# A change to a kernel

A Trainium2 kernel in raw Bass. Each change is traced through the code before it is run; then its result is given, and at the end why.

## The inputs

From the reference program:

~~~python
D_MODEL = 1024
BATCH = 1
SEQ = 1024
DEPTH = 2
GRID_W = 64
CTX_LEN = 256
MIX_WIDTH = D_MODEL
F_GROUPS = 4
F_CH = MIX_WIDTH // 2 // F_GROUPS
F_WIDTH = F_GROUPS * F_CH
H_DIFF = 4
DH = MIX_WIDTH // 2 // H_DIFF // 2
DV = 2 * DH
QK_WIDTH = H_DIFF * 2 * DH
ATT_WIDTH = H_DIFF * DV
F0 = 0
Q0 = F0 + F_WIDTH
K0 = Q0 + QK_WIDTH
V0 = K0 + QK_WIDTH
G0 = V0 + ATT_WIDTH
EVEN_IN = G0 + MIX_WIDTH
CONV_WIDTH = MIX_WIDTH
CONV_K = 3
ODD_IN = 4 * CONV_WIDTH
N_EVEN = (DEPTH + 1) // 2
N_ODD = DEPTH // 2
ROPE_BASE = 10000.0
Q_BLOCK = 128
EPS = 1e-6
ATTN_SCALE = DH ** -0.5
DEPTH_2 = 1
D_RG = D_MODEL
RG_BLOCK_W = 256
RG_BLOCKS = D_RG // RG_BLOCK_W
CONV_W = 4
RG_C = 8.0
HG_EXPAND = 128
HG_HEADS = D_MODEL // HG_EXPAND
HG_DK = HG_EXPAND
HG_DV = D_MODEL // HG_HEADS
HG_CHUNK = 32
F_MIN = 1e-30
D_FF = 4 * D_MODEL
NORM_EPS = 1e-6
SPLIT_SIZES = (D_RG, D_RG, HG_HEADS * HG_DK, HG_HEADS * HG_DK, HG_HEADS * HG_DV, HG_HEADS * HG_DV, D_MODEL, D_MODEL)
def setup_inputs(seed=0):
    out = dict(first_inputs(seed))
    for name, value in second_inputs(seed + 1).items():
        if name != "x":
            out[name + "_2"] = value
    return out
def setup_inputs(seed=0):
    import zlib
    import numpy as np
    out = dict(_drawn_inputs(seed))
    spreads = {}
    factors = {'even_q_norm': 8.0,
     'even_k_norm': 8.0,
     'even_lambda_q1': 8.0,
     'even_lambda_q2': 3.228,
     'even_subln': 6.681,
     'norm_mix_2': 7.257,
     'b_r_2': 45.131,
     'b_i_2': 35.306,
     'hg_norm_2': 24.88,
     'norm_mlp_2': 18.59,
     'norm_final_2': 7.419,
     'conv_b_2': 6.322}
    for name, (base, spread) in spreads.items():
        noise = np.random.default_rng([zlib.crc32(name.encode()), seed]).standard_normal(out[name].shape)
        drawn = base * np.exp(spread * noise) if base else spread * noise
        out[name] = __import__('jax').numpy.asarray(drawn.astype(out[name].dtype))
    for name, factor in factors.items():
        out[name] = (out[name] * factor).astype(out[name].dtype)
    return out
~~~

## The kernel

This version passes the check below. Parts that the changes do not touch are left out, as marked.

~~~python
import concourse.bass as bass
from concourse import mybir
import numpy as np
F32 = mybir.dt.float32
F32R = mybir.dt.float32r
I32 = mybir.dt.int32
ALU = mybir.AluOpType
ACT = mybir.ActivationFunctionType
AX = mybir.AxisListType
P = 128
D = 1024
N = 1024
NC = 256
NK = NC + N
KT = D // P
NT = N // P
GRID_W = 64
GROUPS = 4
HEADS = 4
DH = 64
HG_HEADS = 8
LEVELS = 7
EPS = 1e-6
LAM_INIT = 0.8 - 0.6 * float(np.exp(-0.3 * 0))
SCALE = DH ** -0.5
F_MIN = 1e-30
RG_C = 8.0
# ... lines 28 to 33 left out
HALF_ROWS = ("even_q_norm", "even_k_norm")
LAMBDAS = ("even_lambda_q1", "even_lambda_k1", "even_lambda_q2", "even_lambda_k2")
def columns_of(params):
    at, out = 0, {}
    for name, rows in params:
        out[name] = at
        at += rows
    return out, at
COL1, N1 = columns_of(PARAMS1)
COL2, N2 = columns_of(PARAMS2)
PHASES = [("four", 4), ("q", 4), ("k", 4), ("v", 4), ("g", 8), ("eo", 8), ("oi", 32), ("oo", 8),
          ("rg", 32), ("hg", 40), ("ho", 8), ("mlp", 64)]
BASE = {}
# ... lines 47 to 50 left out
UNITS = _at
def shape_tables():
    ident = np.eye(P, dtype=np.float32)
# ... lines 54 to 61 left out
    row = np.arange(256)
# ... lines 63 to 73 left out
    for lev in range(LEVELS):
        L = 1 << lev
        t = [x for x in range(P) if (x // L) % 2 == 1]
        for j, tt in enumerate(t):
# ... lines 78 to 82 left out
def build(nc, I, out_dram, x_scratch):
    names = {}
    def sem(name):
        if name not in names:
            names[name] = nc.alloc_semaphore(name)
        return names[name]
    base = 16512
    def at(name, offset, shape, dt=F32):
        return nc.alloc_sbuf_tensor_at(name, [P] + list(shape), dt, offset=base + offset)
    KB = 1024
# ... lines 93 to 99 left out
    ident, ones, blocks = basic[:, 0:P], basic[:, P:2 * P], basic[:, 2 * P:3 * P]
# ... lines 101 to 103 left out
    M = at("M", c0 + 2560, [48, 2])
# ... lines 105 to 110 left out
    ZERO = Dv[:, 24:32]
    LB = Dv[:, 32:40]
    OMLB = Dv[:, 40:48]
    SPL = Dv[:, 48:56]
    EPSC = Dv[:, 56:57]
    NLAM = Dv[:, 57:58]
    SUBG = Dv[:, 58:59]
    NSPL = Dv[:, 64:72]
    y0 = 92 * KB
    x0 = y0 + 32 * KB
    t0 = x0 + 32 * KB
    Y = at("Y", y0, [KT, N])
    X = at("X", x0, [KT, N])
# ... lines 124 to 139 left out
    chan = at("chan", t0 + 34 * KB, [2 * P])
    qT = at("qT", x0, [HEADS, N])
    kT = at("kT", x0 + 16 * KB, [HEADS, NK])
    vT = at("vT", x0 + 36 * KB, [10, 4 * P])
    s0 = x0 + 56 * KB
    qsq = at("qsq", s0, [NK])
    qR = at("qR", s0 + 5 * KB, [NK])
    rope = at("rope", y0 + 16 * KB, [2, N])
    qz = at("qz", y0 + 24 * KB, [N])
    qraw = at("qraw", x0 + 48 * KB, [2, N])
    kraw = at("kraw", x0 + 46 * KB, [2, NK])
    qzs = at("qzs", y0 + 28 * KB, [N])
    prob = at("prob", 0, [2, 2, NK])
    probT = at("probT", 20 * KB, [2, 10, P])
    qs = at("qs", 30 * KB, [2, 2, P])
    acol = at("acol", 32 * KB, [2, 16])
    ocol = at("ocol", 33 * KB, [96])
    obig = at("obig", 34 * KB, [32, 2 * DH])
    osq = at("osq", 50 * KB, [32 // 4, 2 * DH])
    osc = at("osc", 54 * KB, [2, 4, P])
    cgs = at("cgs", t0, [N])
    up = at("up", t0 + 4 * KB, [N + 2])
    cv = at("cv", t0 + 9 * KB, [N])
    sg = at("sg", t0 + 13 * KB, [N])
    cv2 = at("cv2", t0 + 17 * KB, [N])
    xp = at("xp", t0, [N + 3])
    xc = at("xc", t0 + 5 * KB, [2, N])
    xch = at("xch", t0 + 13 * KB, [2, N], F32R)
    mixg = at("mixg", t0 + 13 * KB, [2, N])
    xcl = at("xcl", t0 + 21 * KB, [2, N], F32R)
    gel = at("gel", t0 + 29 * KB, [2, N])
    ra = at("ra", t0 + 37 * KB, [2, N])
# ... lines 172 to 189 left out
    PS = nc.alloc_psum_tensor("PS", [P, 4096], F32)
    def acc(s):
        return PS[:, s * 1024:(s + 1) * 1024]
    def bank(b, n=512, off=0):
        return PS[:, b * 512 + off:b * 512 + off + n]
    w_loaded = [sem("w_loaded0"), sem("w_loaded1")]
# ... lines 196 to 199 left out
    def got(eng, i, n, b):
        eng.wait_ge(acc_ready, i * n + (b + 3))
    NORM = {"nx": 0, "nc": 1, "n1": 2, "n2": 3, "n3": 4, "n4": 5}
    SPLIT = {"eo": 0, "oo": 1, "ho": 2, "mlp": 3}
    def evacuated(eng, i, n, b):
        eng.wait_ge(acc_free[b % 2], i * (n // 2) + (b // 2 + 2))
    phase_end = sem("phase_end")
    met = {"pe": 0, "act": 0, "dve": 0}
    def rendezvous(name, eng):
        met[name] += 1
        eng.drain().then_inc(phase_end, 1)
        eng.wait_ge(phase_end, 3 * met[name])
    nW = I
    def mat(ap):
        return ap.rearrange("(k p) m -> p k m", p=P)
# ... lines 215 to 223 left out
    def sp_program(sp):
        def unit_from(u, slot, dst, src):
            need = sp.snap(u + 1)
            sp.wait_ge(sem("rows_cleared"), 1)
            sp.wait_ge(lo_ready, need)
            sp.dma_start(dst, src).then_inc(w_loaded[slot], 16)
        def units(phase, n_iter, cols, m):
            n = len(cols)
            with sp.Fori(1, n_iter + 1) as i:
                for j, (off, step) in enumerate(cols):
                    col = sp.snap(i * step + (off - step))
                    unit_from(i * n + (BASE[phase] + j - n), j % 2, Wraw[:, j % 2, :, :], m[:, :, bass.ds(col, P)])
# ... lines 236 to 250 left out
        for t in range(NT + 2):
            sp.wait_ge(sem("xs_free"), t + 1)
            sp.dma_start(xs[:, t % 2, :], xr[:, t, :] if t < NT else cr[:, t - NT, :]).then_inc(sem(f"xs_loaded{t % 2}"), 16)
            if t < 4:
                sp.dma_start(adaW[:, t, :, :], ada[:, 0, :, t * 256:(t + 1) * 256]).then_inc(sem(f"ada_loaded{t}"), 16)
        with sp.Fori(1, 6) as i:
            layer = sp.snap(i // 3)
            for s in range(4):
                col = sp.snap((i % 3) * 1024 + s * 256)
                sp.wait_ge(sem("rows_cleared"), 1)
                sp.wait_ge(sem("ada_free"), i * 4 + (s + 1))
                sp.dma_start(adaW[:, s, :, :], ada[:, bass.ds(layer, 1), :, bass.ds(col, 256)].rearrange(
                    "p l k m -> p (l k) m")).then_inc(sem(f"ada_loaded{s}"), 16)
# ... lines 264 to 296 left out
        for t in range(NT):
            sp.wait_ge(sem("os_ready"), t + 1)
            sp.dma_start(orow[:, t, :], os_[:, t % 2, :]).then_inc(sem(f"stored{t % 2}"), 16)
        sp.wait_ge(sem("stored0"), 16 * (NT // 2))
        sp.wait_ge(sem("stored1"), 16 * (NT // 2))
    n_params = sum(2 if n in HALF_ROWS else 1 for n, _ in PARAMS1 + PARAMS2)
    def pool_program(pool):
        def split(u, slot, tiles=KT):
            pool.wait_ge(hi_ready, u + 1)
            pool.tensor_tensor(Wlo[:, slot, 0:tiles, :], Wraw[:, slot, 0:tiles, :],
                               Whi[:, slot, 0:tiles, :].bitcast(F32), ALU.subtract).then_inc(lo_ready, 1)
        def splits(a, b):
            with pool.Fori(0, (b - a) // 2) as i:
                for s in range(2):
                    split(i * 2 + (a + s), (a + s) % 2)
        pool.sem_inc(lo_ready, 2)
        splits(0, BASE["eo"])
        pool.wait_ge(phase_end, 2 * 3)
        pool.memset(qs[:, :, :, :], 0.0)
        pool.drain()
        with pool.Fori(0, 16) as j:
            for s in range(2):
                h, c = pool.snap(j // 4), pool.snap((j % 4) * 256 + s * 128)
                pool.wait_ge(sem("s_psum"), j * 4 + (2 * s + 2))
                for m in range(2):
                    r = slice(64 * m, 64 * m + 64)
                    pool.tensor_copy(qs[r, s, m, :].rearrange("p (a n) -> p a n", a=1), qT[r, bass.ds(h, 1), bass.ds(c, P)]).then_inc(sem("qs_ready"), 1)
                    pool.drain()
        splits(BASE["eo"], BASE["rg"])
        with pool.Fori(0, 4) as i:
            for j in range(8):
                split(i * 8 + (BASE["rg"] + j), j % 2, 4 if j in (4, 5) else KT)
        splits(BASE["hg"], UNITS)
    gate = lambda l: 24 * l + 16
    COPY, IDN, SQRT, SQUARE = ACT.Copy, ACT.Identity, ACT.Sqrt, ACT.Square
    def act_program(act):
        def split(u, slot, load, tiles=KT):
            act.wait_ge(w_loaded[slot], load)
            act.wait_ge(acc_ready, u + 1)
            act.activation(Whi[:, slot, 0:tiles, :], Wraw[:, slot, 0:tiles, :], COPY).then_inc(hi_ready, 1)
        def split_next(i, n, b, tiles=KT):
            b += 1
            if b < UNITS:
                split(i * n + b, b % 2, i * (8 * n) + 16 * (b // 2 + 1), tiles)
        def norm(tag, src, n, tiles_hi, shift, b0, squares=True):
            for k in range(KT if squares else 0):
                act.wait_ge(sem("sq_free"), KT * NORM[tag] + k + 1)
                act.activation(sq[:, k % 2, 0:n], src[:, k, 0:n], SQUARE).then_inc(sem("sq_ready"), 1)
            act.wait_ge(sem("sq_free"), KT * (NORM[tag] + 1) + 2)
            act.activation(Rn[:, 0:n], bank(b0, n), SQRT, bias=EPSC, scale=1.0 / D).then_inc(sem("rms_root"), 1)
            if tiles_hi is None:
                return
            for k in range(KT):
                act.wait_ge(sem("scaled"), KT * NORM[tag] + k + 1)
                act.activation(tiles_hi[:, k, 0:n], tn[:, k % 2, 0:n], IDN, bias=shift(k)).then_inc(sem("norm_hi"), 1)
        def square(i, n, b, k, s, tag):
            evacuated(act, i, n, b)
            act.wait_ge(sem("sq_free"), k + (KT * NORM[tag] + 1))
            act.activation((sq2 if tag == "n4" else sq)[:, s, :], X[:, k, :], SQUARE).then_inc(sem("sq_ready"), 1)
        def split_y(tag):
            for k in range(KT):
                act.activation(Hh[:, k, :], Y[:, k, :], COPY).then_inc(sem("y_hi"), 1)
        act.wait_ge(sem("p1_ready"), 1)
        act.activation(cs[:, :, 0], P1[:, COL1["c"]:COL1["c"] + 8], ACT.Silu).then_inc(sem("cs_ready"), 1)
        act.activation(cs[:, :, 1], P1[:, COL1["c_ctx"]:COL1["c_ctx"] + 8], ACT.Silu).then_inc(sem("cs_ready"), 1)
        act.wait_ge(sem("lb_shifted"), 1)
        act.activation(small[:, 0:8], small[:, 0:8], ACT.Exp).then_inc(sem("lb_exp"), 1)
        act.wait_ge(sem("lam_abs"), 1)
        act.activation(small[:, 32:40], small[:, 24:32], ACT.Exp, scale=-1.0).then_inc(sem("lam_exp"), 1)
        for t in range(NT + 2):
            act.wait_ge(sem("xt_ready"), t + 1)
            dst = X[:, :, t * P:(t + 1) * P] if t < NT else Xc[:, :, (t - NT) * P:(t - NT + 1) * P]
            act.activation(dst, acc(t % 2).rearrange("p (k n) -> p k n", k=KT), COPY).then_inc(sem("xt_free"), 1)
        act.drain()
        act.dma_start(x_scratch, X[:, :, :].rearrange("p k n -> p (k n)")).then_inc(sem("x_saved"), 16)
        act.wait_ge(sem("lamsum"), 1)
        act.activation(small[:, 8:10], bank(7, 2), ACT.Exp).then_inc(sem("lamexp"), 1)
        norm("nx", X, N, Hh, lambda k: M[:, k, 0:1], 4)
        norm("nc", Xc, NC, Hch, lambda k: M[:, k, 1:2], 6)
# ... lines 376 to 380 left out
        def uf_out(g):
            split_next(0, 2, BASE["four"] + g)
            got(act, 0, 2, BASE["four"] + g)
            if g >= 2:
                act.wait_ge(sem("chan_psum"), g - 1)
            act.activation(uf[:, g % 2, :], acc(g % 2), COPY).then_inc(acc_free[g % 2], 1)
        def fold_copy(g):
            act.wait_ge(sem("chan_psum"), g + 1)
            act.activation(Zf[:, g % 2, 0:2, :, :, :].rearrange("p a h c n -> p (a h c n)"), bank(6, N), COPY).then_inc(sem("hi_copied"), 1)
        def fourier_out(g):
            act.wait_ge(sem("fourier_psum"), g + 1)
            act.activation(Y[:, g, :].rearrange("p (n a) -> p a n", a=4), bank(6, N).rearrange("p (a n) -> p a n", a=4),
                           COPY).then_inc(sem("fourier_out"), 1)
        def qk_square(c):
            u = BASE["q"] + c
# ... lines 396 to 403 left out
            if c >= 4:
                act.activation(kraw[:, c % 2, N:NK], bank(6, NC), COPY).then_inc(sem("ctx_free"), 1)
            act.activation((qraw if c < 4 else kraw)[:, c % 2, 0:N], acc(u % 2), COPY).then_inc(acc_free[u % 2], 1)
        def qk_root(c):
            act.wait_ge(sem("qssq"), c + 1)
            act.wait_ge(sem("qR_free"), c + 1)
            act.activation(qR[:, 0:N], bank(4, N), SQRT, bias=EPSC, scale=1.0 / DH)
            if c >= 4:
                act.activation(qR[:, N:NK], bank(7, NC), SQRT, bias=EPSC, scale=1.0 / DH)
            act.drain().then_inc(sem("qroot"), 1)
        def v_copy(c):
            u = BASE["v"] + c
            split_next(0, 2, u)
            got(act, 0, 2, u)
            if c:
                act.wait_ge(sem("v_psum"), c)
            act.activation(qsq[:, 0:N], acc(u % 2), COPY)
            act.activation(qsq[:, N:NK], bank(6, NC), COPY)
            act.drain().then_inc(acc_free[u % 2], 1)
# ... lines 423 to 445 left out
        with act.Fori(0, 2) as i:
            for s in range(2):
                split_next(i, 2, BASE["g"] + s)
                got(act, i, 2, BASE["g"] + s)
                act.wait_ge(sem("sg_free"), i * 2 + (s + 1))
                act.activation((qsq, qR)[s][:, 0:N], acc(s), ACT.Silu).then_inc(acc_free[s], 1)
        with act.Fori(0, 2) as i:
            for s in range(2):
                split_next(i, 2, BASE["g"] + 4 + s)
                got(act, i, 2, BASE["g"] + 4 + s)
                act.activation(Y[:, i * 2 + (4 + s), :], acc(s), ACT.Silu).then_inc(acc_free[s], 1)
        rendezvous("act", act)
        def exps(i, s, m):
            if m == 0:
                act.wait_ge(sem("o_psum"), i + (s + 1))
            act.wait_ge(sem("negmax"), i * 2 + (2 * s + m + 1))
            act.activation(prob[:, s, m, :], PS[:, 1536 * m:1536 * m + NK], ACT.Exp, bias=acol[:, s, 2 + m:3 + m],
                           scale=SCALE, accum_out=acol[:, s, 4 + m:5 + m]).then_inc(sem("exp_ready"), 1)
        def weights_out(i, s, g):
            n = 4 if g < 2 else 2
            act.wait_ge(sem("pt_psum"), i * 3 + (3 * s + g + 1))
            act.activation(probT[:, s, 4 * g:4 * g + n, :], bank(6 + g % 2, n * P).rearrange("p (t n) -> p t n", n=P),
                           COPY).then_inc(sem("pt_ready"), 1)
        def output_out(i, s):
            act.wait_ge(sem("o_psum"), i + (s + 3))
            act.activation(obig[:, i + s, :], bank(7, P), IDN, scale=acol[:, s, 6:7]).then_inc(sem("o_ready"), 1)
        def tile_pair(i, s, back):
            weights_out(back, 1 - s, 0)
            weights_out(back, 1 - s, 1)
            exps(i, s, 0)
            weights_out(back, 1 - s, 2)
            exps(i, s, 1)
            output_out(back, 1 - s)
        exps(0, 0, 0)
        exps(0, 0, 1)
        with act.Fori(0, 15) as j:
            tile_pair(j * 2, 1, j * 2)
            tile_pair(j * 2 + 2, 0, j * 2)
        tile_pair(30, 1, 30)
        for g in range(3):
            weights_out(30, 1, g)
        output_out(30, 1)
        act.wait_ge(sem("ossq"), 1)
        act.activation(ocol[:, 32:64], ocol[:, 0:32], SQRT, bias=EPSC, scale=1.0 / (2 * DH)).then_inc(sem("oroot"), 1)
        rendezvous("act", act)
        act.dma_start(X[:, :, :].rearrange("p k n -> p (k n)"), x_scratch).then_inc(sem("x_back"), 16)
        split_y("eo")
        with act.Fori(0, 4) as i:
            for s in range(2):
                split_next(i, 2, BASE["eo"] + s)
                square(i, 2, BASE["eo"] + s, i * 2 + s, s, "n1")
        norm("n1", X, N, Hh, lambda k: M[:, 24 + k, 0:1], 4, squares=False)
        with act.Fori(0, 8) as i:
            b = BASE["oi"]
            split_next(i, 4, b)
            got(act, i, 4, b)
            act.wait_ge(sem("cgs_free"), i + 1)
            act.activation(cgs[:, :], acc(0), COPY).then_inc(acc_free[0], 1)
            split_next(i, 4, b + 1)
            split_next(i, 4, b + 2)
# ... lines 506 to 516 left out
        with act.Fori(0, 4) as i:
            b = BASE["rg"]
            for m in range(2):
                split_next(i, 8, b + m)
                got(act, i, 8, b + m)
                act.wait_ge(sem("xp_free"), i * 2 + (m + 1))
                act.activation(xp[:, 3:3 + N], acc(m), COPY).then_inc(acc_free[m], 1)
                act.wait_ge(sem("xc_ready"), i * 2 + (m + 1))
                act.activation(xch[:, m, :], xc[:, m, :], COPY).then_inc(sem("xch_ready"), 1)
            for m in range(2):
                split_next(i, 8, b + 2 + m, 4 if m == 1 else KT)
# ... lines 528 to 531 left out
            got(act, i, 8, b + 4)
            act.activation(ra[:, 1, :], bank(4, N), ACT.Sigmoid, bias=P2[:, bass.ds(i * 2 + (COL2["b_r_2"] + 1), 1)]).then_inc(sem("rg_psum_read"), 1)
            act.activation(ra[:, 0, :], acc(0), ACT.Sigmoid, bias=P2[:, bass.ds(i * 2 + COL2["b_r_2"], 1)]).then_inc(acc_free[0], 1)
            split_next(i, 8, b + 5)
            got(act, i, 8, b + 5)
            act.activation(Y[:, i * 2 + 1, :], bank(6, N), ACT.Sigmoid, bias=P2[:, bass.ds(i * 2 + (COL2["b_i_2"] + 1), 1)]).then_inc(sem("rg_psum_read"), 1)
            act.activation(Y[:, i * 2, :], acc(1), ACT.Sigmoid, bias=P2[:, bass.ds(i * 2 + COL2["b_i_2"], 1)]).then_inc(acc_free[1], 1)
            split_next(i, 8, b + 6)
            for m in range(2):
# ... lines 541 to 543 left out
                act.drain()
                act.activation(ra[:, m, :], ra[:, m, :], ACT.Exp, scale=SPL[:, bass.ds(i * 2 + m, 1)]).then_inc(sem("a_ready"), 1)
                act.wait_ge(sem("w_ready"), i * 2 + (m + 1))
                act.activation(ru[:, :], xp[:, 3:3 + N], SQRT).then_inc(sem("root_ready"), 1)
# ... lines 548 to 554 left out
        with act.Fori(0, 4) as i:
            for s in range(2):
# ... lines 557 to 563 left out
                act.activation(hF[:, :], acc((b + 1) % 2), ACT.Sigmoid)
                act.activation(hk[:, :], acc((b + 1) % 2), ACT.Sigmoid, scale=-1.0).then_inc(acc_free[(b + 1) % 2], 1)
                split_next(i, 10, b + 2)
                got(act, i, 10, b + 2)
                act.activation(ho[:, :], acc(b % 2), COPY).then_inc(acc_free[b % 2], 1)
                act.wait_ge(sem("vt_psum"), i * 2 + (s + 1))
                act.activation(hvt[:, :], bank(6, N), COPY).then_inc(sem("vt_ready"), 1)
                split_next(i, 10, b + 3)
                got(act, i, 10, b + 3)
                act.activation(hg[:, :], acc((b + 1) % 2), ACT.Silu).then_inc(acc_free[(b + 1) % 2], 1)
                split_next(i, 10, b + 4)
                act.wait_ge(sem("kt_psum"), i * 2 + (s + 1))
                act.activation(hkt[:, :], bank(6, N), COPY).then_inc(sem("kt_ready"), 1)
                got(act, i, 10, b + 4)
                act.activation(hm[:, :], acc(b % 2), ACT.Sigmoid).then_inc(acc_free[b % 2], 1)
                act.wait_ge(sem("ho_psum"), i * 2 + (s + 1))
                act.activation(hk[:, :], bank(4, N), SQUARE).then_inc(sem("hosq"), 1)
                act.wait_ge(sem("hossq"), i * 2 + (s + 1))
                act.activation(hF[:, :], bank(6, N), SQRT, bias=EPSC, scale=1.0 / P).then_inc(sem("horoot"), 1)
        rendezvous("act", act)
        split_y("ho")
# ... lines 585 to 589 left out
        def mlp_chunk(c, last):
            for k in range(8):
# ... lines 592 to 595 left out
                act.wait_ge(sem("usq_ready"), c * 8 + (k + 1))
                act.activation(Uh[:, k, :], sq2[:, k % 2, :], COPY).then_inc(sem("uh_ready"), 1)
            for k in range(8):
                if not (last and k == 7):
# ... lines 600 to 606 left out
        for t in range(NT):
            act.wait_ge(sem("out_psum"), t + 1)
            if t >= 2:
                act.wait_ge(sem(f"stored{t % 2}"), 16 * (t // 2))
            act.activation(os_[:, t % 2, :], acc(t % 2), COPY).then_inc(sem("os_ready"), 1)
    def dve_program(dve):
        stt, tt, ts = dve.scalar_tensor_tensor, dve.tensor_tensor, dve.tensor_scalar
# ... lines 614 to 628 left out
        def split_y(tag):
            for k in range(KT):
                dve.wait_ge(sem("y_hi"), KT * SPLIT[tag] + k + 1)
                tt(Hl[:, k, :], Y[:, k, :], Hh[:, k, :].bitcast(F32), ALU.subtract).then_inc(sem("y_lo"), 1)
        def residual(tag, layer):
            with dve.Fori(0, 4) as i:
                for s in range(2):
                    got(dve, i, 2, BASE[tag] + s)
                    k = i * 2 + s
                    if layer is None:
                        tt(X[:, k, :], X[:, k, :], acc(s), ALU.add).then_inc(acc_free[s], 1)
                    else:
                        stt(X[:, k, :], acc(s), M[:, i * 2 + (gate(layer) + s), 0:1], X[:, k, :], ALU.mult,
                            ALU.add).then_inc(acc_free[s], 1)
            dve.drain()
# ... lines 644 to 698 left out
        with dve.Fori(0, 6) as i:
            for s in range(4):
                dve.wait_ge(sem("ada_psum"), i * 4 + (s + 1))
                dve.tensor_copy(mrow[0:2, bass.ds(i * 1024 + s * 256, 256)], bank(4 + s, 256)[0:2]).then_inc(sem("m_ready"), 1)
        dve.wait_ge(sem("m_psum"), 1)
        bias = P1[:, COL1["ada_b"]:COL1["ada_b"] + 48].rearrange("p (a b) -> p a b", b=1).to_broadcast([P, 48, 2])
# ... lines 705 to 712 left out
        dve.drain()
        dve.wait_ge(sem("xt_free"), NT + 2 + 2)
        norm("nx", X, N, Hh, Hl, lambda k: A0[:, k:k + 1], lambda k: M[:, k, 0:1])
        norm("nc", Xc, NC, Hch, Hcl, lambda k: A0c[:, k:k + 1], lambda k: M[:, k, 1:2])
        dve.wait_ge(sem("x_saved"), 16)
        rendezvous("dve", dve)
        for g in range(GROUPS):
            lo = bank(4, N).rearrange("p (a h c n) -> p a h c n", a=2, h=2, c=2)
            Z = Zf[:, g % 2, :, :, :, :]
# ... lines 722 to 753 left out
        with dve.Fori(0, 2) as i:
            for s in range(2):
                h = dve.snap(i * 256 + s * 128)
                dve.wait_ge(sem("v_psum"), i * 2 + (s + 1))
                dve.tensor_copy(vT[:, 2:10, bass.ds(h, P)], bank(4, N).rearrange("p (t v) -> p t v", v=P))
                dve.tensor_copy(vT[:, 0:2, bass.ds(h, P)], bank(7, 2 * P).rearrange("p (t v) -> p t v", v=P))
                dve.drain().then_inc(sem("v_out"), 1)
        with dve.Fori(0, 2) as i:
            for s in range(2):
                evacuated(dve, i, 2, BASE["g"] + s)
                tt(Y[:, i * 2 + s, :], Y[:, i * 2 + s, :], (qsq, qR)[s][:, 0:N], ALU.mult).then_inc(sem("sg_free"), 1)
        rendezvous("dve", dve)
        def front(i, s):
            for m in range(2):
                dve.wait_ge(sem("s_psum"), i * 2 + (2 * s + m + 5))
                dve.reduce_max(acol[:, s, m:m + 1], PS[:, 1536 * m:1536 * m + NK], AX.X)
                dve.drain()
                ts(acol[:, s, 2 + m:3 + m], acol[:, s, m:m + 1], -SCALE, None, ALU.mult).then_inc(sem("negmax"), 1)
        def combine(i, s):
            dve.wait_ge(sem("exp_ready"), i * 2 + (2 * s + 2))
            dve.reciprocal(acol[:, s, 6:8], acol[:, s, 4:6])
            dve.drain()
            stt(acol[:, s, 8:9], acol[:, s, 4:5], acol[:, s, 7:8], NLAM, ALU.mult, ALU.mult)
            dve.drain()
            stt(prob[:, s, 0, :], prob[:, s, 1, :], acol[:, s, 8:9], prob[:, s, 0, :], ALU.mult, ALU.add).then_inc(sem("weights_ready"), 1)
        front(0, 0)
        combine(0, 0)
        with dve.Fori(0, 15) as j:
            for s in (1, 0):
                front(j * 2 + (0 if s else 2), s)
                combine(j * 2 + (0 if s else 2), s)
        front(30, 1)
        combine(30, 1)
        dve.wait_ge(sem("o_ready"), 32)
        for q in range(4):
            o8 = obig[:, 8 * q:8 * q + 8, :]
            tt(osq[:, :, :], o8, o8, ALU.mult)
            dve.drain()
            dve.tensor_reduce(ocol[:, 8 * q:8 * q + 8], osq[:, :, :], AX.X, ALU.add)
            dve.drain()
        dve.drain().then_inc(sem("ossq"), 1)
        dve.wait_ge(sem("oroot"), 1)
        dve.reciprocal(ocol[:, 64:96], ocol[:, 32:64])
        dve.drain()
        for b in range(8):
            dve.wait_ge(sem("osc_free"), b + 1)
            tt(osc[:, b % 2, :, :], obig[:, 4 * b:4 * b + 4, :],
               ocol[:, 64 + 4 * b:68 + 4 * b].rearrange("p (a b) -> p a b", b=1).to_broadcast([P, 4, P]), ALU.mult).then_inc(sem("osc_ready"), 1)
            dve.wait_ge(sem("oT_psum"), b + 1)
            yv = Y[:, 4 + b // 2, (b % 2) * 512:(b % 2) * 512 + 512]
            stt(yv, bank(6 + b % 2), SUBG, yv, ALU.mult, ALU.mult).then_inc(sem("oT_free"), 1)
        rendezvous("dve", dve)
        split_y("eo")
# ... lines 807 to 837 left out
        with dve.Fori(0, 4) as i:
# ... lines 839 to 852 left out
            for m in range(2):
# ... lines 854 to 860 left out
                dve.drain()
                stt(tmp, tmp, 1.0, ru[:, :], ALU.add, ALU.mult).then_inc(sem("w_ready"), 1)
                dve.wait_ge(sem("root_ready"), i * 2 + (m + 1))
                tt(yf, yf, ru[:, :], ALU.mult).then_inc(sem("ru_free"), 1)
# ... lines 865 to 874 left out
        def level_scores(i, s, lev):
            L = 1 << lev
            dve.wait_ge(sem("mk_loaded"), 16)
            dve.wait_ge(sem("level_psum"), i * 14 + (7 * s + lev + 1))
            dve.copy_predicated(hP[:, :].rearrange("p (c b two l) -> p c b two l", c=8, two=2, l=L)[:, :, :, 1, :],
                                mk[:, lev:lev + 1, :].to_broadcast([P, 8, 64]).rearrange("p c (b l) -> p c b l", l=L),
                                bank(4 + lev % 2).rearrange("p (c b l) -> p c b l", c=8, l=L)).then_inc(sem("level_read"), 1)
        dve.wait_ge(sem("mk_loaded"), 16)
        with dve.Fori(0, 4) as i:
            for s in range(2):
# ... lines 885 to 889 left out
                ts(hF[:, :], hF[:, :], omlb, lb, ALU.mult, ALU.add)
                ts(hk[:, :], hk[:, :], omlb, None, ALU.mult).then_inc(sem("hk_ready"), 1)
                dve.drain()
                ts(hF[:, :], hF[:, :], F_MIN, None, ALU.max)
                for lev in range(LEVELS):
                    L = 1 << lev
# ... lines 896 to 942 left out
        with dve.Fori(0, 4) as c:
# ... lines 944 to 951 left out
            for k in range(8):
                got(dve, c, 16, BASE["mlp"] + 8 + k)
                tt(X[:, k, :], X[:, k, :], acc(k % 2), ALU.add).then_inc(acc_free[k % 2], 1)
            dve.drain()
        dve.drain()
        norm("n4", X, N, None, None, lambda k: P2[:, COL2["norm_final_2"] + k:COL2["norm_final_2"] + k + 1], None)
    def pe_program(pe):
        mm = pe.matmul
        def products(i, n, b, rhs, start=0, kt=KT, first=False):
            hi, lo = rhs
            slot = b % 2
# ... lines 963 to 973 left out
            last.then_inc(acc_ready, 1)
        def unit(i, n, b, rhs=(Hh, Hl), first=False):
            products(i, n, b, rhs, first=first)
        def norm_sum(tag, n, b0, k, s, start=False, stop=False):
            ring = sq2 if tag == "n4" else sq
            pe.wait_ge(sem("sq_ready"), k + (KT * NORM[tag] + 1))
            for c in range(0, n, 512):
                w = min(512, n - c)
                ins = mm(PS[:, b0 * 512 + c:b0 * 512 + c + w], ones, ring[:, s, c:c + w], start=start, stop=stop)
            ins.then_inc(sem("sq_free"), 1)
        def norm_sums(tag, n, b0):
            for k in range(KT):
                norm_sum(tag, n, b0, k, k % 2, k == 0, k == KT - 1)
        def h_tile(tag):
            return lambda k: pe.wait_ge(sem("norm_lo"), KT * NORM[tag] + k + 1)
        for name, n in (("xs_free", 2), ("ada_free", 4), ("xt_free", 2), ("s_psum", 4), ("o_psum", 2), ("osc_free", 2),
                        ("z_free", 2), ("sq_free", 2)):
            pe.sem_inc(sem(name), n)
        pe.sem_inc(acc_ready, 2)
        pe.sem_inc(acc_free[0], 1)
        pe.sem_inc(acc_free[1], 1)
        pe.wait_ge(sem("const_loaded"), 16)
        pe.wait_ge(sem("params_loaded"), 16 * n_params)
        pe.transpose(bank(6, N1), rows[0:N1, 0, :], ident[0:N1, 0:N1])
        pe.transpose(bank(6, N2, 128), rows[0:N2, 1, :], ident[0:N2, 0:N2]).then_inc(sem("p_psum"), 1)
        for t in range(NT + 2):
            pe.wait_ge(sem(f"xs_loaded{t % 2}"), 16 * (t // 2 + 1))
            pe.wait_ge(sem("xt_free"), t + 1)
            for k in range(KT):
                ins = pe.transpose(acc(t % 2)[:, k * P:(k + 1) * P], xs[:, t % 2, k * P:(k + 1) * P], ident)
            ins.then_inc(sem("xt_ready"), 1)
            pe.drain().then_inc(sem("xs_free"), 1)
        pe.wait_ge(sem("cs_ready"), 2)
        pe.wait_ge(sem("lamprod"), 1)
        with pe.Fori(0, 6) as i:
            for s in range(4):
# ... lines 1010 to 1013 left out
                ins.then_inc(sem("ada_psum"), 1)
                pe.drain().then_inc(sem("ada_free"), 1)
        pe.wait_ge(sem("m_ready"), 24 + 4)
        pe.wait_ge(sem("xt_free"), NT + 2 + 2)
        for k in range(48):
            ins = pe.transpose(bank(0, 2, 2 * k), mrow[0:2, k * P:(k + 1) * P], ident[0:2, 0:2])
        ins.then_inc(sem("m_psum"), 1)
        mm(bank(7, 2), ones[0:64, :], small[0:64, 16:18], start=True, stop=True).then_inc(sem("lamsum"), 1)
        norm_sums("nx", N, 4)
        norm_sums("nc", NC, 6)
        rendezvous("pe", pe)
        pe.wait_ge(sem("chan_loaded"), 16)
        def half(u, h):
            slot = u % 2
            if h == 0:
                pe.wait_ge(lo_ready, u + 3)
                pe.wait_ge(acc_free[slot], u // 2 + 1)
            c = slice(h * 512, h * 512 + 512)
            out = acc(slot)[:, c]
            for k in range(KT):
                mm(out, Whi[:, slot, k, :], Hh[:, k, c], start=(k == 0), stop=False)
                mm(out, Whi[:, slot, k, :], Hl[:, k, c], start=False, stop=False)
                last = mm(out, Wlo[:, slot, k, :], Hh[:, k, c], start=False, stop=(k == KT - 1))
            return last
        def chan_dft(g):
            pe.wait_ge(acc_free[g % 2], g // 2 + 2)
            if g:
                pe.wait_ge(sem("fold_done"), g)
                pe.wait_ge(sem("hi_copied"), g)
            if g >= 2:
                pe.wait_ge(sem("fourier_out"), g - 1)
            for t in range(NT):
                ins = mm(bank(4 + t // 2, 256, (t % 2) * 256), uf[:, g % 2, t * P:(t + 1) * P], chan[:, :], start=True, stop=True)
            ins.then_inc(sem("chan_psum"), 1)
        def token_dft(g):
            pe.wait_ge(sem("fold_ready"), g + 1)
            pe.wait_ge(sem("hi_copied"), min(g + 2, GROUPS))
            if g:
                pe.wait_ge(sem("fourier_out"), g)
            for a in range(4):
                for q in range(4):
                    ins = mm(bank(6, 256, a * 256), Zf[:, g % 2, a, q // 2, q % 2, :], tok[:, q // 2, q % 2, a, :], start=(q == 0), stop=(q == 3))
            ins.then_inc(sem("fourier_psum"), 1)
        def qk_sum(c):
            pe.wait_ge(sem("qsq_ready"), c + 1)
            if c:
                pe.wait_ge(sem("qroot"), c)
            for h in range(2):
                ins = mm(bank(4 + h), blocks, qsq[:, h * 512:(h + 1) * 512], start=True, stop=True)
            if c >= 4:
                ins = mm(bank(7, NC), blocks, qsq[:, N:NK], start=True, stop=True)
            ins.then_inc(sem("qssq"), 1)
        def context(u):
            s = u % 2
            for k in range(KT):
                mm(bank(6, NC), Whi[:, s, k, :], Hch[:, k, :], start=(k == 0), stop=False)
                mm(bank(6, NC), Whi[:, s, k, :], Hcl[:, k, :], start=False, stop=False)
                last = mm(bank(6, NC), Wlo[:, s, k, :], Hch[:, k, :], start=False, stop=(k == KT - 1))
            return last
        def v_turn(c):
            evacuated(pe, 0, 2, BASE["v"] + c)
            if c:
                pe.wait_ge(sem("v_out"), c + 1)
            for t in range(10):
                out = bank(4 + t // 4, P, (t % 4) * P) if t < 8 else bank(7, P, (t - 8) * P)
                ins = pe.transpose(out, qsq[:, t * P:(t + 1) * P], ident)
            ins.then_inc(sem("v_psum"), 1)
# ... lines 1081 to 1122 left out
            half(BASE["v"] + c, 1)
            if c == 0:
                pe.wait_ge(sem("ctx_free"), 5)
            context(BASE["v"] + c).then_inc(acc_ready, 1)
        half(BASE["g"], 0)
        v_turn(3)
        half(BASE["g"], 1).then_inc(acc_ready, 1)
        unit(0, 2, BASE["g"] + 1)
        with pe.Fori(1, 4) as i:
            for s in range(2):
                unit(i, 2, BASE["g"] + s)
        rendezvous("pe", pe)
        def scores(i, s, m, first=False):
            h = pe.snap(i // 8)
            pe.wait_ge(sem("qs_ready"), i * 2 + (2 * s + 2))
            if not first:
                pe.wait_ge(sem("exp_ready"), i * 2 + (2 * s + m - 1))
            for c in range(0, NK, 512):
                w = min(512, NK - c)
                ins = mm(PS[:, 1536 * m + c:1536 * m + c + w].rearrange("p (a n) -> p a n", a=1), qs[:, s, m, :],
                         kT[:, bass.ds(h, 1), c:c + w], start=True, stop=True)
            ins.then_inc(sem("s_psum"), 1)
        def turn(i, s, g, first=False):
            if g == 0:
                pe.wait_ge(sem("weights_ready"), i + (s + 1))
            if g == 1 and not first:
                pe.wait_ge(sem("o_ready"), i + s)
            elif g == 2 or (g == 0 and not first):
                pe.wait_ge(sem("pt_ready"), i * 3 + (3 * s + g // 2))
            for t in range(4 * g, min(4 * g + 4, 10)):
                ins = pe.transpose(bank(6 + g % 2, P, (t % 4) * P), prob[:, s, 0, t * P:(t + 1) * P], ident)
            ins.then_inc(sem("pt_psum"), 1)
        def output(i, s):
            hc = pe.snap((i // 8) * P)
            pe.wait_ge(sem("pt_ready"), i * 3 + (3 * s + 3))
            for t in range(10):
                ins = mm(bank(7, P), probT[:, s, t, :], vT[:, t, bass.ds(hc, P)], start=(t == 0), stop=(t == 9))
            ins.then_inc(sem("o_psum"), 1)
        def tile_pair(i, s, back, first=False):
            scores(i, s, 0)
            turn(back, 1 - s, 0, first)
            turn(back, 1 - s, 1, first)
            scores(i, s, 1)
            turn(back, 1 - s, 2, first)
            output(back, 1 - s)
        scores(0, 0, 0, True)
        scores(0, 0, 1, True)
        tile_pair(0, 1, 0, True)
        with pe.Fori(1, 16) as j:
            tile_pair(j * 2, 0, j * 2 - 2)
            tile_pair(j * 2, 1, j * 2)
        for g in range(3):
            turn(30, 1, g)
        output(30, 1)
        for b in range(8):
            pe.wait_ge(sem("osc_ready"), b + 1)
            pe.wait_ge(sem("oT_free"), b + 1)
            for t in range(4):
                ins = pe.transpose(bank(6 + b % 2, P, t * P), osc[:, b % 2, t, :], ident)
            ins.then_inc(sem("oT_psum"), 1)
            pe.drain().then_inc(sem("osc_free"), 1)
        rendezvous("pe", pe)
        def dense(ph, tag, norm_tag):
            unit(0, 2, BASE[ph], first=lambda k: pe.wait_ge(sem("y_lo"), KT * SPLIT[ph] + k + 1))
            unit(0, 2, BASE[ph] + 1)
            norm_sum(norm_tag, N, 4, 0, 0, start=True)
            with pe.Fori(1, 4) as i:
                unit(i, 2, BASE[ph])
                norm_sum(norm_tag, N, 4, i * 2 - 1, 1)
                unit(i, 2, BASE[ph] + 1)
                norm_sum(norm_tag, N, 4, i * 2, 0)
            norm_sum(norm_tag, N, 4, 7, 1, stop=True)
# ... lines 1195 to 1222 left out
        with pe.Fori(0, 4) as i:
            for s in range(2):
# ... lines 1225 to 1239 left out
                def level(lev):
                    L = 1 << lev
# ... lines 1242 to 1281 left out
        def mlp_chunk(c, last):
            for j in range(8):
                unit(c, 16, BASE["mlp"] + j, first=h_tile("n3") if j == 0 else False)
            for j in range(8):
                unit(c, 16, BASE["mlp"] + 8 + j, (Uh, Ul),
                     first=(lambda k: pe.wait_ge(sem("ul_ready"), c * 8 + (k + 1))) if j == 0 else False)
                if last and j:
                    norm_sum("n4", N, 4, j - 1, (j - 1) % 2, start=(j == 1))
# ... lines 1290 to 1306 left out
_TABLES = ("basic", "chan_dft", "token_dft", "rope", "masks")
_INS = ["x", "ctx", "ada_w", "even_w_in", "even_w_out", "odd_w_in", "odd_w_out", "w_in_2", "w_r_2", "w_i_2",
        "w_out_2", "w_up_2", "w_down_2"] + [n for n, _ in PARAMS1] + [n for n, _ in PARAMS2]
def kernel(**inputs):
# ... lines 1311 to 1316 left out
    for name, a in named.items():
        a = np.ascontiguousarray(a)
        arrays[f"in_{name}"] = a
        aps[name] = nc.dram_tensor(f"in_{name}", a.shape, mybir.dt.from_np(a.dtype), kind="ExternalInput").ap()
    out = nc.dram_tensor("out", (1, N, D), F32, kind="ExternalOutput").ap()
    x_scratch = nc.dram_tensor("x_scratch", (P, KT * N), F32).ap()
# ... lines 1323 to 1326 left out
~~~

## The check

Each version is built for the chip and then run in the instruction-level simulator with its race detector on. The run must end, and the outputs must be finite and agree with the reference within bounds. A version can fail by a data race, a semaphore race, a deadlock, NaN or inf, wrong values, a read of memory that it has not written, or a refusal by the build. The simulator fills memory that was never written with NaN and refuses most reads of bytes that still belong to an earlier tile.

## Change 1, to the kernel above

~~~diff
--- before.py
+++ after.py
@@ -149,14 +149,17 @@
     qraw = at("qraw", x0 + 48 * KB, [2, N])
     kraw = at("kraw", x0 + 46 * KB, [2, NK])
     qzs = at("qzs", y0 + 28 * KB, [N])
-    prob = at("prob", 0, [2, 2, NK])
-    probT = at("probT", 20 * KB, [2, 10, P])
-    qs = at("qs", 30 * KB, [2, 2, P])
-    acol = at("acol", 32 * KB, [2, 16])
-    ocol = at("ocol", 33 * KB, [96])
-    obig = at("obig", 34 * KB, [32, 2 * DH])
-    osq = at("osq", 50 * KB, [32 // 4, 2 * DH])
-    osc = at("osc", 54 * KB, [2, 4, P])
+    prob = [[at(f"prob{s}{m}", off, [NK]) for m, off in enumerate(pair)]
+            for s, pair in enumerate(((16 * KB, 21 * KB), (48 * KB, 53 * KB), (26 * KB, 58 * KB)))]
+    obig = at("obig", x0 + 56 * KB, [32, 2 * DH])
+    probT = at("probT", x0 + 72 * KB, [2, 10, P])
+    qs = at("qs", 31 * KB, [2, P])
+    osq = at("osq", 63 * KB, [2, 2 * DH])
+    acol = at("acol", x0 + 82 * KB, [3, 16])
+    ocol = at("ocol", x0 + 82 * KB + 256, [96])
+    osc = at("osc", 16 * KB, [2, 4, P])
+    S0, S1, PT, OUT = 0, NK, 2 * NK, 3 * NK
+    BLOCKS = HEADS * NT
     cgs = at("cgs", t0, [N])
     up = at("up", t0 + 4 * KB, [N + 2])
     cv = at("cv", t0 + 9 * KB, [N])
@@ -312,16 +315,22 @@
         pool.sem_inc(lo_ready, 2)
         splits(0, BASE["eo"])
         pool.wait_ge(phase_end, 2 * 3)
-        pool.memset(qs[:, :, :, :], 0.0)
-        pool.drain()
-        with pool.Fori(0, 16) as j:
-            for s in range(2):
-                h, c = pool.snap(j // 4), pool.snap((j % 4) * 256 + s * 128)
-                pool.wait_ge(sem("s_psum"), j * 4 + (2 * s + 2))
-                for m in range(2):
-                    r = slice(64 * m, 64 * m + 64)
-                    pool.tensor_copy(qs[r, s, m, :].rearrange("p (a n) -> p a n", a=1), qT[r, bass.ds(h, 1), bass.ds(c, P)]).then_inc(sem("qs_ready"), 1)
-                    pool.drain()
+        def block_query(b):
+            if b >= 2:
+                pool.wait_ge(sem("s0_psum"), 3 * (b - 1))
+                pool.wait_ge(sem("s1_psum"), 3 * (b - 1))
+            pool.tensor_scalar(qs[:, b % 2, :], qT[:, b // NT, (b % NT) * P:(b % NT + 1) * P], SCALE, None,
+                               ALU.mult).then_inc(sem("qs_ready"), 1)
+        def block_square(b):
+            pool.wait_ge(sem("o_ready"), b + 1)
+            if b >= 2:
+                pool.wait_ge(sem("o_summed"), b - 1)
+            pool.tensor_tensor(osq[:, b % 2, :], obig[:, b, :], obig[:, b, :], ALU.mult).then_inc(sem("osq_ready"), 1)
+        for b in range(BLOCKS + 5):
+            if b < BLOCKS:
+                block_query(b)
+            if b >= 5:
+                block_square(b - 5)
         splits(BASE["eo"], BASE["rg"])
         with pool.Fori(0, 4) as i:
             for j in range(8):
@@ -455,36 +464,26 @@
                 got(act, i, 2, BASE["g"] + 4 + s)
                 act.activation(Y[:, i * 2 + (4 + s), :], acc(s), ACT.Silu).then_inc(acc_free[s], 1)
         rendezvous("act", act)
-        def exps(i, s, m):
-            if m == 0:
-                act.wait_ge(sem("o_psum"), i + (s + 1))
-            act.wait_ge(sem("negmax"), i * 2 + (2 * s + m + 1))
-            act.activation(prob[:, s, m, :], PS[:, 1536 * m:1536 * m + NK], ACT.Exp, bias=acol[:, s, 2 + m:3 + m],
-                           scale=SCALE, accum_out=acol[:, s, 4 + m:5 + m]).then_inc(sem("exp_ready"), 1)
-        def weights_out(i, s, g):
-            n = 4 if g < 2 else 2
-            act.wait_ge(sem("pt_psum"), i * 3 + (3 * s + g + 1))
-            act.activation(probT[:, s, 4 * g:4 * g + n, :], bank(6 + g % 2, n * P).rearrange("p (t n) -> p t n", n=P),
-                           COPY).then_inc(sem("pt_ready"), 1)
-        def output_out(i, s):
-            act.wait_ge(sem("o_psum"), i + (s + 3))
-            act.activation(obig[:, i + s, :], bank(7, P), IDN, scale=acol[:, s, 6:7]).then_inc(sem("o_ready"), 1)
-        def tile_pair(i, s, back):
-            weights_out(back, 1 - s, 0)
-            weights_out(back, 1 - s, 1)
-            exps(i, s, 0)
-            weights_out(back, 1 - s, 2)
-            exps(i, s, 1)
-            output_out(back, 1 - s)
-        exps(0, 0, 0)
-        exps(0, 0, 1)
-        with act.Fori(0, 15) as j:
-            tile_pair(j * 2, 1, j * 2)
-            tile_pair(j * 2 + 2, 0, j * 2)
-        tile_pair(30, 1, 30)
-        for g in range(3):
-            weights_out(30, 1, g)
-        output_out(30, 1)
+        def exps(b):
+            for m in range(2):
+                act.wait_ge(sem("negmax"), 2 * b + m + 1)
+                act.activation(prob[b % 3][m][:, :], PS[:, (S0, S1)[m]:(S0, S1)[m] + NK], ACT.Exp,
+                               bias=acol[:, b % 3, 5 + m:6 + m], accum_out=acol[:, b % 3, 7 + m:8 + m]).then_inc(sem("exp_ready"), 1)
+        def weights_out(b):
+            act.wait_ge(sem("pt_psum"), b + 1)
+            if b:
+                act.wait_ge(sem("o_psum"), b)
+            act.activation(probT[:, b % 2, :, :].rearrange("p t n -> p (t n)"), PS[:, PT:PT + NK], COPY).then_inc(sem("pt_ready"), 1)
+        def output_out(b):
+            act.wait_ge(sem("o_psum"), b + 1)
+            act.activation(obig[:, b, :], PS[:, OUT:OUT + P], IDN, scale=acol[:, b % 3, 9:10]).then_inc(sem("o_ready"), 1)
+        for c in range(BLOCKS + 4):
+            if c >= 4:
+                output_out(c - 4)
+            if 3 <= c < BLOCKS + 3:
+                weights_out(c - 3)
+            if c < BLOCKS:
+                exps(c)
         act.wait_ge(sem("ossq"), 1)
         act.activation(ocol[:, 32:64], ocol[:, 0:32], SQRT, bias=EPSC, scale=1.0 / (2 * DH)).then_inc(sem("oroot"), 1)
         rendezvous("act", act)
@@ -763,34 +762,39 @@
                 evacuated(dve, i, 2, BASE["g"] + s)
                 tt(Y[:, i * 2 + s, :], Y[:, i * 2 + s, :], (qsq, qR)[s][:, 0:N], ALU.mult).then_inc(sem("sg_free"), 1)
         rendezvous("dve", dve)
-        def front(i, s):
-            for m in range(2):
-                dve.wait_ge(sem("s_psum"), i * 2 + (2 * s + m + 5))
-                dve.reduce_max(acol[:, s, m:m + 1], PS[:, 1536 * m:1536 * m + NK], AX.X)
-                dve.drain()
-                ts(acol[:, s, 2 + m:3 + m], acol[:, s, m:m + 1], -SCALE, None, ALU.mult).then_inc(sem("negmax"), 1)
-        def combine(i, s):
-            dve.wait_ge(sem("exp_ready"), i * 2 + (2 * s + 2))
-            dve.reciprocal(acol[:, s, 6:8], acol[:, s, 4:6])
-            dve.drain()
-            stt(acol[:, s, 8:9], acol[:, s, 4:5], acol[:, s, 7:8], NLAM, ALU.mult, ALU.mult)
-            dve.drain()
-            stt(prob[:, s, 0, :], prob[:, s, 1, :], acol[:, s, 8:9], prob[:, s, 0, :], ALU.mult, ALU.add).then_inc(sem("weights_ready"), 1)
-        front(0, 0)
-        combine(0, 0)
-        with dve.Fori(0, 15) as j:
-            for s in (1, 0):
-                front(j * 2 + (0 if s else 2), s)
-                combine(j * 2 + (0 if s else 2), s)
-        front(30, 1)
-        combine(30, 1)
-        dve.wait_ge(sem("o_ready"), 32)
-        for q in range(4):
-            o8 = obig[:, 8 * q:8 * q + 8, :]
-            tt(osq[:, :, :], o8, o8, ALU.mult)
-            dve.drain()
-            dve.tensor_reduce(ocol[:, 8 * q:8 * q + 8], osq[:, :, :], AX.X, ALU.add)
-            dve.drain()
+        def shifts(b):
+            s = b % 3
+            for i in range(2):
+                dve.wait_ge(sem("s0_psum"), 3 * b + i + 1)
+                dve.reduce_max(acol[:, s, i:i + 1], bank(i), AX.X)
+            dve.wait_ge(sem("s0_psum"), 3 * b + 3)
+            dve.wait_ge(sem("s1_psum"), 3 * b + 3)
+            dve.reduce_max(acol[:, s, 2:4], bank(2).rearrange("p (m n) -> p m n", m=2), AX.X)
+            dve.drain()
+            dve.tensor_reduce(acol[:, s, 5:6], acol[:, s, 0:3], AX.X, ALU.max, negate=True).then_inc(sem("negmax"), 1)
+            dve.reduce_max(acol[:, s, 4:5], bank(3, N), AX.X)
+            dve.drain()
+            dve.tensor_reduce(acol[:, s, 6:7], acol[:, s, 3:5], AX.X, ALU.max, negate=True).then_inc(sem("negmax"), 1)
+        def combine(b):
+            s = b % 3
+            dve.wait_ge(sem("exp_ready"), 2 * b + 2)
+            if b >= 3:
+                dve.wait_ge(sem("o_ready"), b - 2)
+            dve.reciprocal(acol[:, s, 9:11], acol[:, s, 7:9])
+            dve.drain()
+            stt(acol[:, s, 11:12], acol[:, s, 7:8], acol[:, s, 10:11], NLAM, ALU.mult, ALU.mult)
+            dve.drain()
+            stt(prob[s][0][:, :], prob[s][1][:, :], acol[:, s, 11:12], prob[s][0][:, :], ALU.mult, ALU.add).then_inc(sem("weights_ready"), 1)
+        def block_sum(b):
+            dve.wait_ge(sem("osq_ready"), b + 1)
+            dve.tensor_reduce(ocol[:, b:b + 1], osq[:, b % 2, :], AX.X, ALU.add).then_inc(sem("o_summed"), 1)
+        for c in range(BLOCKS + 6):
+            if c < BLOCKS:
+                shifts(c)
+            if 1 <= c < BLOCKS + 1:
+                combine(c - 1)
+            if c >= 6:
+                block_sum(c - 6)
         dve.drain().then_inc(sem("ossq"), 1)
         dve.wait_ge(sem("oroot"), 1)
         dve.reciprocal(ocol[:, 64:96], ocol[:, 32:64])
@@ -986,7 +990,7 @@
                 norm_sum(tag, n, b0, k, k % 2, k == 0, k == KT - 1)
         def h_tile(tag):
             return lambda k: pe.wait_ge(sem("norm_lo"), KT * NORM[tag] + k + 1)
-        for name, n in (("xs_free", 2), ("ada_free", 4), ("xt_free", 2), ("s_psum", 4), ("o_psum", 2), ("osc_free", 2),
+        for name, n in (("xs_free", 2), ("ada_free", 4), ("xt_free", 2), ("osc_free", 2),
                         ("z_free", 2), ("sq_free", 2)):
             pe.sem_inc(sem(name), n)
         pe.sem_inc(acc_ready, 2)
@@ -1132,48 +1136,36 @@
             for s in range(2):
                 unit(i, 2, BASE["g"] + s)
         rendezvous("pe", pe)
-        def scores(i, s, m, first=False):
-            h = pe.snap(i // 8)
-            pe.wait_ge(sem("qs_ready"), i * 2 + (2 * s + 2))
-            if not first:
-                pe.wait_ge(sem("exp_ready"), i * 2 + (2 * s + m - 1))
-            for c in range(0, NK, 512):
-                w = min(512, NK - c)
-                ins = mm(PS[:, 1536 * m + c:1536 * m + c + w].rearrange("p (a n) -> p a n", a=1), qs[:, s, m, :],
-                         kT[:, bass.ds(h, 1), c:c + w], start=True, stop=True)
-            ins.then_inc(sem("s_psum"), 1)
-        def turn(i, s, g, first=False):
-            if g == 0:
-                pe.wait_ge(sem("weights_ready"), i + (s + 1))
-            if g == 1 and not first:
-                pe.wait_ge(sem("o_ready"), i + s)
-            elif g == 2 or (g == 0 and not first):
-                pe.wait_ge(sem("pt_ready"), i * 3 + (3 * s + g // 2))
-            for t in range(4 * g, min(4 * g + 4, 10)):
-                ins = pe.transpose(bank(6 + g % 2, P, (t % 4) * P), prob[:, s, 0, t * P:(t + 1) * P], ident)
+        def scores(b):
+            s, h = b % 2, b // NT
+            pe.wait_ge(sem("qs_ready"), b + 1)
+            if b:
+                pe.wait_ge(sem("exp_ready"), 2 * b)
+            for i, (k0, k1, w) in enumerate(((0, 256, 512), (512, 768, 512), (1024, 0, 256))):
+                mm(PS[:, S0 + k0:S0 + k0 + w], qs[0:64, s, :], kT[0:64, h, k0:k0 + w], start=True, stop=True).then_inc(sem("s0_psum"), 1)
+                mm(PS[:, S1 + k1:S1 + k1 + w], qs[64:128, s, :], kT[64:128, h, k1:k1 + w], start=True, stop=True).then_inc(sem("s1_psum"), 1)
+        def turn(b):
+            pe.wait_ge(sem("weights_ready"), b + 1)
+            if b:
+                pe.wait_ge(sem("pt_ready"), b)
+            if b >= 2:
+                pe.wait_ge(sem("o_ready"), b - 1)
+            for t in range(10):
+                ins = pe.transpose(PS[:, PT + t * P:PT + (t + 1) * P], prob[b % 3][0][:, t * P:(t + 1) * P], ident)
             ins.then_inc(sem("pt_psum"), 1)
-        def output(i, s):
-            hc = pe.snap((i // 8) * P)
-            pe.wait_ge(sem("pt_ready"), i * 3 + (3 * s + 3))
+        def output(b):
+            h = b // NT
+            pe.wait_ge(sem("pt_ready"), b + 1)
             for t in range(10):
-                ins = mm(bank(7, P), probT[:, s, t, :], vT[:, t, bass.ds(hc, P)], start=(t == 0), stop=(t == 9))
+                ins = mm(PS[:, OUT:OUT + P], probT[:, b % 2, t, :], vT[:, t, h * P:(h + 1) * P], start=(t == 0), stop=(t == 9))
             ins.then_inc(sem("o_psum"), 1)
-        def tile_pair(i, s, back, first=False):
-            scores(i, s, 0)
-            turn(back, 1 - s, 0, first)
-            turn(back, 1 - s, 1, first)
-            scores(i, s, 1)
-            turn(back, 1 - s, 2, first)
-            output(back, 1 - s)
-        scores(0, 0, 0, True)
-        scores(0, 0, 1, True)
-        tile_pair(0, 1, 0, True)
-        with pe.Fori(1, 16) as j:
-            tile_pair(j * 2, 0, j * 2 - 2)
-            tile_pair(j * 2, 1, j * 2)
-        for g in range(3):
-            turn(30, 1, g)
-        output(30, 1)
+        for c in range(BLOCKS + 3):
+            if c < BLOCKS:
+                scores(c)
+            if 2 <= c < BLOCKS + 2:
+                turn(c - 2)
+            if c >= 3:
+                output(c - 3)
         for b in range(8):
             pe.wait_ge(sem("osc_ready"), b + 1)
             pe.wait_ge(sem("oT_free"), b + 1)
~~~

### Trace

1. Hunks.
- Layout: six `prob` tensors, moved `obig`, `probT`, `qs`, `osq`, `acol`, `ocol`, `osc`; PSUM columns `S0, S1, PT, OUT = 0, 1280, 2560, 3840`.
- Pool: `block_query` scales queries into `qs`; `block_square` fills `osq`. Semaphores `s0_psum`, `s1_psum`, `o_ready`, `o_summed`, `qs_ready`, `osq_ready`.
- ScalarE: `exps`, `weights_out`, `output_out`, unrolled.
- VectorE: `shifts`, `combine`, `block_sum`.
- PE initial increments: `s_psum` and `o_psum` removed.
- PE: `scores` as 64-row matmuls, `turn`, `output`.

2. Bytes. `NK` fp32 is 5 KiB. The `prob` tensors take 16-21, 21-26, 48-53, 53-58, 26-31 and 58-63 KiB. `qs` takes 31-32 and `osq` 63-64. These are disjoint. `x0` = 124 KiB, so `vT` ends at 180; `obig` takes 180-196, `probT` 196-206, `acol` 206 KiB plus 192 B, and `ocol` ends at 206 KiB plus 640 B. The end is 16512 + 210944 + 640 = 228096, against 229376. It fits. `obig` covers `qsq` and `qR`, whose last readers are before the second `rendezvous`. Most of lines 93-110 and lines 124-139 are left out, so a persistent tensor near 206 KiB cannot be excluded or assumed.

3. Initial values. `s_psum` and `o_psum` lose 4 and 2. The new waits use `o_psum` as b and b + 1 and do not use `s_psum`; the count from zero matches. `osc_free` keeps 2, as its loop needs.

4. Pool. It waits `phase_end` 6, the second rendezvous. Query b = 0 and 1 need nothing; b = 2 waits for 3 on both score semaphores, which is `scores(0)` complete, before overwriting `qs[:,0]`. Last, b = 31 waits 90. The operands are SBUF, fp32, two-dimensional. Each core handles the same partitions in and out. `block_square(b)` waits `o_ready` b + 1, and `o_summed` b - 1 frees slot b % 2. The memset has gone; does anything read unwritten `qs`? The matmuls read rows 0:64 and 64:128, all written by the full-height `tensor_scalar`.

5. Scores in PSUM. Trip b = 0: S0 writes columns 0-512 (bank 0), S1 key 256 writes 1536-2048 (bank 3); then bank 1 and bank 4 (2048-2560); then 1024-1280 and 1280-1536, both in bank 2. Keys are covered: S0 0-1280, S1 256-768, 768-1280, 0-256. No matmul crosses a bank. Both operands of each matmul start on the same row, 0 or 64.

6. Do the last two collide? `qs[0:64]` and `qs[64:128]` are different row tiles, and both write bank 2 on all quadrants, 256 columns each, with nothing between them. The Trainium skill's PSUM page says that two TensorE writes from different row tiles of one tiling mode into one bank × quadrant raise the collision error, and that software has to order them. On the chip this pair is exposed. In the code, no wait separates them; only PE program order does, with disjoint columns. Whether the simulator's detector works at this grain within one engine is not shown by any line. This remains open as a possible B. The flags do no harm: both use `start=True`, which clears bits but leaves S0's finished data.

7. VectorE `shifts(b)`. It reads bank 0 after `s0_psum` 3b + 1 while PE writes banks 3 and onward; bank 1 after 3b + 2 while PE may be in banks 4 and 2. Bank 2 is read after 3 on both semaphores. Banks 3 and 4 are also covered by `s1_psum` 3b + 3. Column 2 of `acol` gets S0's tail, 3 gets S1's head, 4 gets the rest of S1. `acol[0:3]` gives minus max in 5, and `acol[3:5]` gives it in 6, each after a `drain`. ScalarE's first exp reads banks 0-2 while VectorE reads 3-4. The second reads 2-4 only after the second `negmax`, when VectorE has finished. No overlap.

8. Values. Queries carry SCALE, the bias is minus the max of scaled scores, and activation scale is left at its default. Sums land in 7 and 8, reciprocals in 9 and 10, and column 11 is sum0 / sum1 × NLAM. `output_out` scales by column 9. This is p0/sum0 + NLAM·p1/sum1, the earlier algebra.

9. Slot reuse. `exps(3)` rewrites `prob[0]`; at ScalarE c = 3 `weights_out(0)` waits `pt_psum` 1 first, so `turn(0)` has read it. `negmax` 7 comes after `combine(0)`, covering `prob[0][1]` and columns 7 and 8. `combine(3)` rewrites column 9 after `o_ready` 1. `weights_out(2)` overwrites `probT[0]` after `o_psum` 2, past `output(0)`. Middle trip b = 16: slots 1 and 0 follow the same waits.

10. Bank 7 holds PT columns 3584-3840 and OUT 3840-3968. `turn(2)` waits `pt_ready` 2 and `o_ready` 1, so both ScalarE reads are over. `output(1)` follows `turn(2)` on PE. Would `weights_out(2)` read beside it? It waits `o_psum` 2, which `output(1)` gives. `output_out(1)` and `weights_out(2)` are ahead of `turn(3)`'s `o_ready` 2 and `pt_ready` 3.
At the tail, `output(31)` has no turn before it to guard `output_out(30)`. It waits `pt_ready` 32 from `weights_out(31)`, which follows `output_out(30)` at c = 34 in ScalarE's strict FIFO. Ordered.

11. Deadlock. PE c = 5: `scores(5)` needs `exps(4)`. ScalarE c = 4 runs `output_out(0)`, needing `output(0)` from PE c = 3, and `weights_out(1)`, needing `turn(1)` from PE c = 3 and `o_psum` 1. VectorE c = 4 has `shifts(4)`, then `combine(3)`, needing `o_ready` 1. Pool iteration 5 issues query 5, then waits `o_ready` 1; query 6 follows without depending on `scores(6)`. `block_sum(0)` at c = 6 takes pool iteration 5's result. At the end, pool b = 36 squares block 31 and VectorE c = 37 sums it. Every wait points backward.

12. After the loop. `ossq` follows the sum of block 31, hence `osq_ready` 32, hence the pool's last read of `obig` and write of `osq`. The pool joins no rendezvous, but this covers both, and its `qT` reads are before PE's `qs_ready` 32. `osc` overwrites `prob[0][0]`; its last reader `turn(30)` precedes `output(31)` and so `oroot`. Bank 6 and 7 transposes wait `osc_ready`, after every ScalarE read.

13. Operands. `tensor_reduce` with `negate=True` on SBUF, and `reduce_max` with one PSUM input, are single-input forms; the Trainium skill does not say anything against them. The builder's signature for `negate` is not printed.

14. Weighing. Slots, counts, bank sharing between engines, and the tail all close. The one open item is the bank 2 pair of step 6, a conflict on silicon but between two instructions of one in-order queue writing disjoint bytes. The riskiest access is `output(31)` into bank 7, closed by `pe.wait_ge(sem("pt_ready"), b + 1)`. The forecast is a pass, with B as the main alternative.

Verdict before the run: it passes the check (chance of passing: 64 in 100).

### Result

The version failed with a data race.

~~~text
PsumBankConflict: PSUM bank conflict (core 0): PE WRITE(PS) and the earlier PE WRITE(PS) both use PSUM bank 2, partitions 0-31, and nothing orders them: the earlier instruction is PE instruction #1852 and engine PE is only synchronized with PE instructions through #1847. PSUM collision: two Tensor Engine matmuls from different row tiles (stationary operands at SBUF partitions 0 and 64, tiling mode 64x128) write the same PSUM bank quadrant (partitions 0-127 and 0-127) without ordering. The PE array runs different row tiles of one tiling mode concurrently; on trn2 this is NRT error 1004 (PSUM_COLLISION) at 4 or more fp32 columns per matmul and silently wrong sums at 1-2 columns.
Prior Instruction I-6541 :  PE Matmult out=[dt.float32@PS_set+1024:[[4096, 128], [1, 256]]] in=[dt.float32@kT_80_set+1024:[[5120, 64], [1, 256]], dt.float32@qs_97_set:[[256, 64], [1, 128]]] start_tensor_calc=True stop_tensor_calc=True tile_size=(64, 128) tile_position=(0, 0)  update:S[s0_psum]++1
Current Instruction I-6542 :  PE Matmult out=[dt.float32@PS_set+1280:[[4096, 128], [1, 256]]] in=[dt.float32@kT_80_set+327680:[[5120, 64], [1, 256]], dt.float32@qs_97_set+16384:[[256, 64], [1, 128]]] start_tensor_calc=True stop_tensor_calc=True tile_size=(64, 128) tile_position=(64, 0)  update:S[s1_psum]++1
~~~

## Trying a fix

Step 6 names this pair. I-6541 and I-6542, at `PS_set+1024` and `PS_set+1280`, are the two matmuls of the last score trip. Row tiles 0 and 64 share bank 2, so the second needs a wait on the first's `s0_psum` increment, the count `3 * b + 3`.

~~~diff
--- before.py
+++ after.py
@@ -1144,4 +1144,6 @@
             for i, (k0, k1, w) in enumerate(((0, 256, 512), (512, 768, 512), (1024, 0, 256))):
                 mm(PS[:, S0 + k0:S0 + k0 + w], qs[0:64, s, :], kT[0:64, h, k0:k0 + w], start=True, stop=True).then_inc(sem("s0_psum"), 1)
+                if i == 2:
+                    pe.wait_ge(sem("s0_psum"), 3 * b + 3)
                 mm(PS[:, S1 + k1:S1 + k1 + w], qs[64:128, s, :], kT[64:128, h, k1:k1 + w], start=True, stop=True).then_inc(sem("s1_psum"), 1)
         def turn(b):
~~~

Each block adds three to `s0_psum`, starting from zero, so the wait holds exactly when the matmul into column 1024 has completed. That matmul is already issued, so no cycle arises. The earlier trips pair banks 0 with 3 and 1 with 4, and `exp_ready` separates blocks. No bytes or counts change. The remaining risk is a hidden fault, above all an overlap of the moved tensors with a tensor in the left-out lines. Chance of passing: 83 in 100.

The patched version passed the check.

The run confirms that the `s0_psum` wait before the last S1 matmul satisfies the check, and the overlap feared in the forecast did not appear; no chip ran the patched version. The patch cures the fault: bank 2's two writes are now ordered by completion. It gives up the concurrency of that pair. Writing S1's bank 2 part in the first trip, with a wait before S0's, would be another place to mend.

## Why change 1 failed

The Trainium skill's PSUM page decides the case: two TensorE writes from different row tiles of one tiling mode may not use one bank × quadrant at once, and software has to order them. Disjoint columns do not help. Before the change, `qs[:, s, m, :]` entered each matmul at full height, with the unused half zeroed by the `memset`, so these matmuls had no row tiles, and `1536 * m` started each score map on a bank of its own. A chip would be harmed: the page measured error 1004 at 4 or more fp32 columns per matmul, and these have 256.

The trace in hindsight. Step 6 found the exact pair and stated the skill's rule, then left it open: "Whether the simulator's detector works at this grain within one engine is not shown by any line." Step 14 then discounted it as "two instructions of one in-order queue writing disjoint bytes". Both grounds of step 14 were already answered by the rule: it concerns two TensorE writes, it goes by bank × quadrant and not by bytes, and it asks software for an ordering that queue order does not give. Step 14 instead named `output(31)` into bank 7 as the riskiest access, although that one was ordered and the bank 2 pair was not. The printed operands `qs[0:64]` and `qs[64:128]`, with targets 1024 and 1280, were enough to forecast a failure.

Step 4 noted that the `memset` had gone, but asked only about unwritten rows; the loss of the full-height matmuls was never weighed as a removed protection.

To carry over. When full-height matmuls are split into row tiles, compute the bank of each output, and require an ordering by completion, such as a semaphore wait, between any two from different row tiles that share a bank and quadrant and could run together, even with disjoint columns on the same PE queue.
